# A change to a kernel

A Trainium2 kernel in raw Bass. Each change is traced through the code before it is run; then its result is given, and at the end why.

## The inputs

From the reference program:

~~~python
D_MODEL = 1024
BATCH = 1
SEQ = 256
DEPTH = 1
D_MIX = D_MODEL
ATT_HEADS = 8
HEAD_DIM = 64
D_ATT = ATT_HEADS * HEAD_DIM
CONV_GROUPS = 8
D_CONV = D_MIX - D_ATT
CONV_WIDTH = 31
Q_BLOCK = 128
N_EXPERTS = 32
TOP_K = 4
D_FF = 1024
SWIGLU_LIMIT = 7.0
SWIGLU_ALPHA = 1.702
RMS_EPS = 1e-6
LN_EPS = 1e-5
MASK_VALUE = -1e30
D_IN = 3 * D_ATT + ATT_HEADS + 2 * D_CONV
kernel_name = "hybrid_fox_conformer_moe_layer"
_drawn_inputs = setup_inputs
def setup_inputs(seed: int = 0) -> dict:
    key = jax.random.key(seed)
    ks = jax.random.split(key, 20)
    f32 = jnp.float32
    nrm = lambda k, shape, s: jax.random.normal(k, shape, f32) * s
    return {
        "x": nrm(ks[0], (BATCH, SEQ, D_MODEL), 1.0),
        "norm_mix_g": 1.0 + nrm(ks[1], (D_MODEL,), 0.02),
        "w_in": nrm(ks[2], (D_MODEL, D_IN), D_MODEL ** -0.5),
        "b_f": jax.random.uniform(ks[3], (ATT_HEADS,), f32, 1.0, 5.0),
        "b_glu": nrm(ks[4], (2 * D_CONV,), 0.02),
        "w_dw": nrm(ks[5], (CONV_WIDTH, D_CONV), CONV_WIDTH ** -0.5),
        "b_dw": nrm(ks[6], (D_CONV,), 0.02),
        "ln_g": 1.0 + nrm(ks[7], (D_CONV,), 0.02),
        "ln_b": nrm(ks[8], (D_CONV,), 0.02),
        "w_out": nrm(ks[9], (D_MIX, D_MODEL), D_MIX ** -0.5),
        "norm_ffn_g": 1.0 + nrm(ks[10], (D_MODEL,), 0.02),
        "w_router": nrm(ks[11], (D_MODEL, N_EXPERTS), D_MODEL ** -0.5),
        "b_router": nrm(ks[12], (N_EXPERTS,), 0.01),
        "w_gu": nrm(ks[13], (N_EXPERTS, D_MODEL, 2 * D_FF), D_MODEL ** -0.5),
        "b_gu": nrm(ks[14], (N_EXPERTS, 2 * D_FF), 0.02),
        "w_down": nrm(ks[15], (N_EXPERTS, D_FF, D_MODEL), D_FF ** -0.5),
        "b_down": nrm(ks[16], (N_EXPERTS, D_MODEL), 0.02),
        "norm_final_g": 1.0 + nrm(ks[17], (D_MODEL,), 0.02),
    }
def setup_inputs(seed=0):
    import zlib
    import numpy as np
    out = dict(_drawn_inputs(seed))
    spreads = {}
    factors = {'b_gu': 5.555, 'b_down': 6.379, 'norm_final_g': 2.869}
    for name, (base, spread) in spreads.items():
        noise = np.random.default_rng([zlib.crc32(name.encode()), seed]).standard_normal(out[name].shape)
        drawn = base * np.exp(spread * noise) if base else spread * noise
        out[name] = __import__('jax').numpy.asarray(drawn.astype(out[name].dtype))
    for name, factor in factors.items():
        out[name] = (out[name] * factor).astype(out[name].dtype)
    return out
~~~

## The kernel

This version passes the check below. Parts that the changes do not touch are left out, as marked.

~~~python
from contextlib import ExitStack
import concourse.bass as bass
import numpy as np
from concourse import mybir
F32 = mybir.dt.float32
BF16 = mybir.dt.bfloat16
I32 = mybir.dt.int32
U32 = mybir.dt.uint32
ALU = mybir.AluOpType
ACT = mybir.ActivationFunctionType
AX = mybir.AxisListType
P = 128
# ... lines 13 to 17 left out
LN_EPS = 1e-5
# ... lines 19 to 24 left out
CAP = 64
def hybrid_layer(nc, x, norm_mix_g, w_in, b_f, b_glu, w_dw, b_dw, ln_g, ln_b, w_out, norm_ffn_g,
                 w_router, b_router, w_gu, b_gu, w_down, b_down, norm_final_g, out):
    _, SEQ, D = x.shape
    HEADS = b_f.shape[0]
    D_CONV = b_dw.shape[0]
    D_ATT = D - D_CONV
    DH = D_ATT // HEADS
    TAPS = w_dw.shape[0]
# ... lines 34 to 36 left out
    KB = D // P
    CB = D_CONV // P
# ... lines 39 to 41 left out
    SCALE = float(DH) ** -0.5
# ... lines 43 to 47 left out
    F_COL = 3 * D_ATT
# ... lines 49 to 58 left out
    GROUPS = [(0, [0, 1, 2, 3]), (0, [4, 5, 6, 7])] + [(1, [h, h + 1]) for h in range(0, HEADS, 2)]
    with ExitStack() as ctx:
        def sb(name, shape, dt):
            return ctx.enter_context(nc.sbuf_tensor(name, shape, dt))
        def sem(name):
            return ctx.enter_context(nc.semaphore(name))
        ring = sb("ring", [P, SLOTS * SLOT], F32)
# ... lines 66 to 68 left out
        def unit(n):
            return ring[:, n * UNIT:(n + 1) * UNIT]
# ... lines 71 to 78 left out
        xn_t = unit(14).rearrange("p (k t) -> p k t", k=KB)
        late_probs = blocks(2, 2).rearrange("p (b n) -> p b n", b=2)
        probs_t = blocks(4, 2).rearrange("p (b n) -> p b n", b=2)
        tok_t = blocks(0).rearrange("p (k c) -> p k c", k=KB)
        act_t_flat = blocks(1)
        act_t = act_t_flat.rearrange("p (j n) -> p j n", j=4)
        scatter_sb = [blocks(11)[:, SEQ * n:SEQ * (n + 1)] for n in range(2)]
        bdown_sb = blocks(12, 2)
        ROWS_SLOT, CONV_SLOT, KEYS_SLOT = 1, 7, 8
        vec_rows = unit(2)[0:28, 0:P]
# ... lines 89 to 94 stand in the diff
        ln_tmp = unit(15)[:, 0:CB * SEQ].rearrange("p (c t) -> p c t", c=CB)
        ln_s = unit(15)[:, 5 * SEQ:7 * SEQ].rearrange("p (n t) -> p n t", n=2)
        channel_sum = ln_s[:, 1, :]
        conv_y = blocks(10, 2).rearrange("p (c t) -> p c t", c=CB)
        att_y = blocks(12, 2).rearrange("p (c t) -> p c t", c=CB)
        conv_odd = blocks(12, 2).rearrange("p (c t) -> p c t", c=CB)
        early_probs = blocks(12, 2).rearrange("p (b n) -> p b n", b=2)
        hn_parts = [[blocks(n).bitcast(BF16) for n in at] for at in ((14, 15, 2), (3, 4, 5))]
# ... lines 103 to 107 left out
        bgu_rows = sb("bgu_rows", [P, HALF], F32)
        extra_sel = sb("extra_sel", [P, 2, 2, CAP], F32)
        ident = sb("ident", [P, P], F32)
        ident_b = sb("ident_b", [P, P], BF16)
        causal = sb("causal", [P, P], BF16)
        upto = sb("upto", [P, P], BF16)
        ones_b = sb("ones_b", [P, P], BF16)
        mean_w = sb("mean_w", [P, P], F32)
        count = sb("count", [P, SEQ], F32)
# ... lines 117 to 123 stand in the diff
        stat = sb("stat", [P, 16], F32)
        amax = sb("amax", [P, len(GROUPS), 4], F32)
        asum = sb("asum", [P, len(GROUPS), 4], F32)
        logits = sb("logits", [P, TB, E + 8 - TOP_K], F32)
        others = sb("others", [P, TB, E + 8 - TOP_K], F32)
        top8 = sb("top8", [P, TB, 8], F32)
        weights = sb("weights", [P, TB, E], F32)
        top_s = sb("top_s", [P, 2, TB], F32)
        chosen = sb("chosen", [P, TB, E], F32)
        chosen_b = sb("chosen_b", [P, TB, E], BF16)
        gates = sb("gates", [P, TB, E], F32)
        place = sb("place", [P, TB, E + 1], F32)
        over_f = sb("over_f", [1, 4, E], F32)
        over = sb("over", [1, 2, E], I32)
        over_all = sb("over_all", [1, 1], I32)
        select = sb("select", [P, TB, CAP], BF16)
        weighted = sb("weighted", [P, TB, 2 * CAP], F32)
# ... lines 141 to 147 stand in the diff
        bdown_in, decay_in, result_out = sem("bdown_in"), sem("decay_in"), sem("result_out")
        glu_in = [{name: sem(f"{name}_in{half}") for name in PIECES[:2]} for half in range(2)]
        piece_in = {name: sem(f"{name}_in") for name in PIECES[2:]}
        slot_full = [sem(f"slot_full{s}") for s in range(SLOTS)]
        slots_used, first_unit_used = sem("slots_used"), sem("first_unit_used")
        ident_step, ident_ready, consts_step, consts_ready = sem("ident_step"), sem("ident_ready"), sem("consts_step"), sem("consts_ready")
        count_step, count_ready, aug_zeroed = sem("count_step"), sem("count_ready"), sem("aug_zeroed")
# ... lines 155 to 160 stand in the diff
        ln_step, normed, swish_sig, conv_ready = sem("ln_step"), sem("normed"), sem("swish_sig"), sem("conv_ready")
        scores_done, max_step, max_ready, exp_done, sum_step, probs_ready = sem("scores_done"), sem("max_step"), sem("max_ready"), sem("exp_done"), sem("sum_step"), sem("probs_ready")
        probs_turned, probs_t_ready, att_done, att_copied = sem("probs_turned"), sem("probs_t_ready"), sem("att_done"), sem("att_copied")
        conv_added, h_done, h_copied, h_squared, h_mean, h_root, h_scale = sem("conv_added"), sem("h_done"), sem("h_copied"), sem("h_squared"), sem("h_mean"), sem("h_root"), sem("h_scale")
        h1_copied, h_turned, ht_ready = sem("h1_copied"), sem("h_turned"), sem("ht_ready")
        part_act, part_dve, part_pool, part_last = sem("part_act"), sem("part_dve"), sem("part_pool"), sem("part_last")
        logits_done = sem("logits_done")
        top_step, top_diff, top_exp, gates_ready = sem("top_step"), sem("top_diff"), sem("top_exp"), sem("gates_ready")
        sentinels_ready, logits_scaled, largest_ready, lowest_masked = sem("sentinels_ready"), sem("logits_scaled"), sem("largest_ready"), sem("lowest_masked")
        others_ready, choice_ready, chosen_ready = sem("others_ready"), sem("choice_ready"), sem("chosen_ready")
        places_done, gates_turned, gates_t_ready, place_ready, over_ready = sem("places_done"), sem("gates_turned"), sem("gates_t_ready"), sem("place_ready"), sem("over_ready")
        select_ready, gathered, tok_t_ready = sem("select_ready"), sem("gathered"), sem("tok_t_ready")
        weighted_ready, weighted_turned, scatter_ready = sem("weighted_ready"), sem("weighted_turned"), sem("scatter_ready")
        gate_clamped, up_clamped, sig_ready, glu_ready, act_ready = sem("gate_clamped"), sem("up_clamped"), sem("sig_ready"), sem("glu_ready"), sem("act_ready")
        act_turned, act_t_ready, y_ready, scattered = sem("act_turned"), sem("act_t_ready"), sem("y_ready"), sem("scattered")
        y_last, extra_sel_ready = sem("y_last"), sem("extra_sel_ready")
# ... lines 177 to 184 stand in the diff
        def piece(name):
            return slot_of_piece(name).rearrange("p (k n) -> p k n", k=4 if name.startswith("out") else KB)
        def chunk(s):
            return ring[:, s * SLOT:(s + 1) * SLOT]
        def slot_of_piece(name):
            return chunk(PIECE_SLOT[name])
        def probs(g):
            return (early_probs if g < 2 else late_probs)[:, g % 2, :]
# ... lines 193 to 205 left out
        def _(sp):
            for t in range(TB):
                sp.dma_start(x_sb[:, t, :], x[0, t * P:(t + 1) * P, :]).then_inc(x_in[t], 16)
            at = 0
            for vec, n in ((norm_mix_g, KB), (b_glu, 2 * CB), (b_dw, CB), (ln_g, CB), (ln_b, CB)):
                sp.dma_start(vec_rows[at:at + n, :], vec.rearrange("(a p) -> a p", p=P)).then_inc(vecs_in, 16)
                at += n
            sp.dma_start(gain_rows, norm_ffn_g.rearrange("(m q) -> m q", q=2 * P)).then_inc(vecs_in, 16)
            sp.dma_start(dw_rows, w_dw).then_inc(dw_in, 16)
            for half in range(2):
                for name in PIECES[:2]:
                    c = PIECE_COLS[name] + 256 * half
                    src = w_in[:, c:c + 256].rearrange("(k p) n -> p k n", p=P)
                    sp.dma_start(piece(name)[:, :, 256 * half:256 * half + 256], src).then_inc(glu_in[half][name], 16)
            for name in PIECES[2:]:
                if name.startswith("out"):
                    first = D_ATT if name == "out_conv" else 0
                    src = w_out[first:first + HALF, :].rearrange("(k p) n -> p k n", p=P)
                else:
                    c = PIECE_COLS[name]
                    src = w_in[:, c:c + 512].rearrange("(k p) n -> p k n", p=P)
# ... lines 227 to 233 stand in the diff
                        KEYS_SLOT: ((count_ready, 1), (decay_in, 32), (scores_done, len(GROUPS))),
                        PIECE_SLOT["out_conv"]: ((conv_added, 1),), PIECE_SLOT["out_att"]: ((h_done, 3),)}
            def load_chunk(e, i, s):
                if i < UP_CHUNKS:
# ... lines 238 to 273 left out
            sp.wait_ge(result_out, 16 * HALVES)
        @block.gpsimd
        def _(pool):
            nc.gpsimd.memset(ident[:, :], 0.0).then_inc(ident_step, 1)
# ... lines 278 to 283 stand in the diff
            nc.gpsimd.memset(ident_b[:, :], 0.0).then_inc(consts_step, 1)
            nc.gpsimd.memset(causal[:, :], 0.0).then_inc(consts_step, 1)
            nc.gpsimd.memset(upto[:, :], 1.0).then_inc(consts_step, 1)
            pool.wait_ge(consts_step, 3)
            nc.gpsimd.affine_select(out=ident_b[:, :], in_=ident_b[:, :], compare_op=ALU.not_equal, fill=1.0,
                                    base=0, pattern=[[-1, P]], channel_multiplier=1).then_inc(consts_ready, 1)
            nc.gpsimd.affine_select(out=causal[:, :], in_=causal[:, :], compare_op=ALU.is_ge, fill=MASK_VALUE,
                                    base=0, pattern=[[-1, P]], channel_multiplier=1).then_inc(consts_ready, 1)
            nc.gpsimd.affine_select(out=upto[:, :], in_=upto[:, :], compare_op=ALU.is_ge, fill=0.0,
                                    base=0, pattern=[[1, P]], channel_multiplier=-1).then_inc(consts_ready, 1)
            pool.wait_ge(consts_ready, 5)
            nc.gpsimd.iota(count_i, pattern=[[1, SEQ]], base=1, channel_multiplier=0).then_inc(count_step, 1)
# ... lines 296 to 313 left out
            nc.gpsimd.tensor_tensor(hn_parts[0][2], hn[0], hn_parts[0][1], ALU.subtract).then_inc(part_pool, 1)
            pool.wait_ge(h_done, 3)
            nc.gpsimd.memset(bdown_sb, 0.0).then_inc(moe_zeroed, 1)
            pool.wait_ge(logits_done, TB)
# ... lines 318 to 324 stand in the diff
            act.wait_ge(ident_ready, 1)
            nc.scalar.activation(stat[:, 15:16], ident[:, 0:1], ACT.Sqrt)
            for t in range(TB):
                act.wait_ge(x_in[t], 16)
                mean_square(x_sb[:, t, :], xn[:, t, :], stat[:, t:t + 1], x_squared)
                act.wait_ge(x_mean, t + 1)
# ... lines 331 to 340 stand in the diff
            act.wait_ge(fg_step, 1)
            nc.scalar.activation(fg[:, 2, :], fg[:, 1, :], ACT.Exp).then_inc(decay_exp, 1)
            act.wait_ge(fg_step, 2)
            nc.scalar.activation(fg[:, 4, :], fg[:, 3, :], ACT.Ln).then_inc(decay_exp, 1)
            act.wait_ge(cols_ready, 2)
            act.wait_ge(pads_ready, 1)
            for c in range(CB):
                act.wait_ge(proj_done, 2 + c)
                nc.scalar.activation(conv_y[:, c, :], work[:, (1 + c) % 4, SEQ:2 * SEQ], ACT.Sigmoid,
                                     bias=cols[:, B_G + c:B_G + c + 1])
                nc.scalar.activation(u_pad[:, c, PAD:PAD + SEQ], work[:, (1 + c) % 4, 0:SEQ], ACT.Identity,
                                     bias=cols[:, B_A + c:B_A + c + 1]).then_inc(proj_copied, 1)
# ... lines 353 to 355 left out
                nc.scalar.activation(conv_odd[:, c, :], u_pad[:, c, 1:1 + SEQ], ACT.Copy, scale=dw_cols[:, c, 1:2]).then_inc(taps_started, 1)
            act.wait_ge(decay_ready, 2)
            act.wait_ge(aug_zeroed, 4)
            act.dma_start(q_aug[DH:DH + 1, :, :], fg[:, 2, :]).then_inc(decay_in, 16)
            act.dma_start(k_aug[DH + 1:DH + 2, :, :], fg[:, 3, :]).then_inc(decay_in, 16)
            def split_heads(n):
                dst, first = (q_aug if n < 8 else k_aug), 4 * (n % 2)
                act.wait_ge(proj_done, n)
                for odd in range(2):
                    h = first + odd
                    done = nc.scalar.activation(
                        dst[0:DH, h:h + 3:2, :],
                        work[DH * odd:DH * odd + DH, BANK_OF[n], :].rearrange("p (c t) -> p c t", c=2), ACT.Copy)
                done.then_inc(proj_copied, 1)
# ... lines 370 to 373 left out
            def copy_values(n):
                act.wait_ge(proj_done, n)
                nc.scalar.activation(v_sb[:, n - 10, :], work[:, BANK_OF[n], :], ACT.Copy).then_inc(proj_copied, 1)
# ... lines 377 to 407 stand in the diff
            copy_output(0)
            for g in range(4, len(GROUPS)):
                exps(g)
# ... lines 411 to 418 left out
            def cast_first_part(t, cut):
                act.wait_ge(h_scale, t + 1)
                nc.scalar.activation(hn_parts[t][0][:, cut], hn[t][:, cut], ACT.Copy, scale=stat[:, 14 + t:15 + t]).then_inc(part_act, 1)
            def cast_second_part(t, cut, rests):
                act.wait_ge(part_dve, rests)
                nc.scalar.activation(hn_parts[t][1][:, cut], hn[t][:, cut], ACT.Copy).then_inc(part_act, 1)
# ... lines 425 to 445 left out
            nc.scalar.activation(gates_t[0:E, :], work[0:E, TURN_BANK, 0:SEQ], ACT.Copy).then_inc(gates_t_ready, 1)
            def expert_pass(n):
# ... lines 448 to 450 left out
                nc.scalar.activation(act_t_flat, work[:, GATE_BANK, :], ACT.Copy).then_inc(act_t_ready, 1)
            def copy_scatter(pair, buffer, rows, scattered_before):
# ... lines 453 to 455 left out
                nc.scalar.activation(scatter_sb[buffer][0:rows, :], work[0:rows, TURN_BANK, 0:TB * P], ACT.Copy).then_inc(scatter_ready, 1)
# ... lines 457 to 482 left out
            for t in range(TB):
                for h in range(2):
                    act.wait_ge(scattered, total * (HALVES * (SEQ // CAP - 1)) + (HALVES * (PAIRS - 1) + 2 * t + h + 1))
# ... lines 486 to 490 left out
        def _(dve):
            V = nc.vector
            def inv_rms(n, src, mid, into, squared_sem, mean_sem, root_sem, scale_sem, roots_before=0):
                dve.wait_ge(squared_sem, n + 1)
                V.tensor_scalar(mid[0], src, 1.0 / D, RMS_EPS, ALU.mult, ALU.add).then_inc(mean_sem, 1)
# ... lines 496 to 498 left out
            def inv_rms_of_halves(n, squared_before, first, second, partial, mid, into, squared_sem, mean_sem, root_sem, scale_sem,
                                  roots_before=0):
                dve.wait_ge(squared_sem, squared_before + 1)
                V.tensor_scalar(partial, first, 1.0 / D, RMS_EPS, ALU.mult, ALU.add).then_inc(mean_sem, 1)
                dve.wait_ge(mean_sem, squared_before + 1)
                dve.wait_ge(squared_sem, squared_before + 2)
                V.tensor_scalar(mid[0], second, 1.0 / D, partial, ALU.mult, ALU.add).then_inc(mean_sem, 1)
# ... lines 506 to 511 stand in the diff
                V.tensor_scalar(xn[:, t, :], x_sb[:, t, :], stat[:, 6 + t:7 + t], None, ALU.mult).then_inc(xn_ready, 1)
            dve.wait_ge(cols_ready, 1)
            for n in range(4):
                t, g = n // 2, n % 2
                dve.wait_ge(xn_turned, n + 1)
                V.tensor_tensor(xn_t[:, 4 * g:4 * g + 4, t * P:(t + 1) * P], work[:, n, :].rearrange("p (k t) -> p k t", k=4),
                                cols[:, G_MIX + 4 * g:G_MIX + 4 * g + 4].unsqueeze(2).to_broadcast([P, 4, P]),
                                ALU.mult).then_inc(xnt_ready, 1)
            dve.wait_ge(proj_copied, 1)
            V.scalar_tensor_tensor(fg[:, 1, :], fg[:, 0, :], -1.0, fg[:, 0, :], ALU.mult, ALU.min).then_inc(fg_step, 1)
            dve.wait_ge(decay_exp, 1)
            V.tensor_scalar(fg[:, 3, :], fg[:, 2, :], 1.0, None, ALU.add).then_inc(fg_step, 1)
            dve.wait_ge(decay_exp, 2)
            V.scalar_tensor_tensor(fg[:, 5, :], fg[:, 0, :], 0.0, fg[:, 4, :], ALU.min, ALU.subtract).then_inc(fg_step, 1)
            V.memset(fg[:, 1, :], 1.0).then_inc(fg_step, 1)
            dve.wait_ge(fg_step, 4)
            V.tensor_tensor_scan(fg[:, 4, :], fg[:, 1, :], fg[:, 5, :], 0.0, ALU.mult, ALU.add).then_inc(fg_step, 1)
            dve.wait_ge(fg_step, 5)
            V.tensor_scalar(fg[:, 2, :], fg[:, 4, :], 1.0 / SCALE, None, ALU.mult).then_inc(decay_ready, 1)
            V.tensor_scalar(fg[:, 3, :], fg[:, 4, :], -1.0 / SCALE, None, ALU.mult).then_inc(decay_ready, 1)
            V.memset(channel_sum, 0.0).then_inc(sum_cleared, 1)
            dve.wait_ge(sum_cleared, 1)
            def glu(c):
                dve.wait_ge(proj_copied, c + 2)
# ... lines 536 to 541 stand in the diff
                for j in range(FIRST, TAPS):
                    acc = (conv_y if (j - FIRST) % 2 == 0 else conv_odd)[:, c, :]
                    if j >= FIRST + 2:
                        dve.wait_ge(tap_done, c * OPS + (j - FIRST - 1))
                    V.scalar_tensor_tensor(acc, u_pad[:, c, j:j + SEQ], dw_cols[:, c, j:j + 1], acc, ALU.mult, ALU.add)\
# ... lines 547 to 568 stand in the diff
                n = len(heads)
                dve.wait_ge(exp_done, g + 1)
                V.reciprocal(asum[:, g, 0:n], asum[:, g, 0:n]).then_inc(sum_step, 1)
                dve.wait_ge(sum_step, g + 1)
                view = probs(g).rearrange("p (n w) -> p n w", w=w)
                V.tensor_tensor(view, view, asum[:, g, 0:n].unsqueeze(2).to_broadcast([P, n, w]), ALU.mult)\
                    .then_inc(probs_ready, 1)
            def copy_turned(g):
                dve.wait_ge(probs_turned, g + 1)
# ... lines 578 to 604 stand in the diff
                    row_max(g)
                if g <= len(GROUPS):
                    normalise(g - 1)
                if g > 3:
                    copy_turned(g - 2)
# ... lines 610 to 615 left out
            def copy_h_turned(t, g):
                dve.wait_ge(h_turned, 2 * t + g + 1)
                V.tensor_tensor(h_t[t][:, 4 * g:4 * g + 4, :], work[:, HT_BANKS[t][g], :].rearrange("p (k t) -> p k t", k=4),
                                cols[:, G_FFN + 4 * g:G_FFN + 4 * g + 4].unsqueeze(2).to_broadcast([P, 4, P]),
                                ALU.mult).then_inc(ht_ready, 1)
            def less_first_part(t, cut, casts):
                dve.wait_ge(part_act, casts)
                V.scalar_tensor_tensor(hn[t][:, cut], hn[t][:, cut], stat[:, 14 + t:15 + t], hn_parts[t][0][:, cut],
                                       ALU.mult, ALU.subtract).then_inc(part_dve, 1)
            def third_part(t, cut, casts):
                dve.wait_ge(part_act, casts)
                V.tensor_tensor(hn_parts[t][2][:, cut], hn[t][:, cut], hn_parts[t][1][:, cut], ALU.subtract).then_inc(part_last, 1)
            whole, halves = slice(0, D), (slice(0, HALF), slice(HALF, D))
            def choose():
                for t in range(TB):
                    dve.wait_ge(logits_done, t + 1)
                    V.scalar_tensor_tensor(logits[:, t, 0:E], work[:, LOGITS_BANKS[t], 0:E], stat[:, 14 + t:15 + t], br_row[:, :],
                                           ALU.mult, ALU.add).then_inc(logits_scaled, 1)
# ... lines 634 to 655 left out
            V.tensor_copy(interleaved(hn[0]), neighbours(resid[:, 0, :])).then_inc(h_copied, 1)
# ... lines 657 to 660 left out
            for half in (slice(0, HALF), slice(HALF, D)):
                dve.wait_ge(h_done, 2 + half.start // HALF)
                V.tensor_copy(interleaved(hn[1][:, half]), neighbours(resid[:, 1, half])).then_inc(h1_copied, 1)
            copy_h_turned(1, 0)
            dve.wait_ge(h_squared, 2)
            V.tensor_scalar(stat[:, 1:2], stat[:, 9:10], 1.0 / D, RMS_EPS, ALU.mult, ALU.add).then_inc(h_mean, 1)
            dve.wait_ge(h_mean, 2)
            dve.wait_ge(h_squared, 3)
            V.tensor_scalar(stat[:, 11:12], stat[:, 0:1], 1.0 / D, stat[:, 1:2], ALU.mult, ALU.add).then_inc(h_mean, 1)
# ... lines 670 to 678 left out
            V.tensor_tensor(place[:, :, 0:E], work[:, TURN_BANK, 0:TB * E].rearrange("p (t e) -> p t e", t=TB), chosen[:, :, :],
                            ALU.mult).then_inc(place_ready, 1)
            dve.wait_ge(place_ready, 1)
            def select_tokens(e, r, g):
                dve.wait_ge(gathered, g)
                for t in range(TB):
                    done = V.tensor_scalar(select[:, t, :], count[:, bass.ds(r * CAP, CAP)], place[:, t, bass.ds(e, 1)], None,
                                           ALU.is_equal)
                done.then_inc(select_ready, 1)
            def weigh_tokens(e, r, parity, turned_before):
                if turned_before is not None:
                    dve.wait_ge(weighted_turned, turned_before)
                for t in range(TB):
                    done = V.tensor_scalar(weighted[:, t, parity * CAP:(parity + 1) * CAP], count[:, bass.ds(r * CAP, CAP)],
                                           place[:, t, bass.ds(e, 1)], gates[:, t, bass.ds(e, 1)], ALU.is_equal, ALU.mult)
                done.then_inc(weighted_ready, 1)
            def expert_pass(n):
# ... lines 696 to 700 left out
                V.tensor_tensor(sig_h, sig_h, gate_h, ALU.mult).then_inc(glu_ready, 1)
                dve.wait_ge(glu_ready, n + 1)
                dve.wait_ge(up_clamped, n + 1)
                V.scalar_tensor_tensor(gate_h.rearrange("p (b j) -> p j b", b=4), up_h.rearrange("p (j b) -> p j b", b=4), 1.0,
                                       sig_h.rearrange("p (j b) -> p j b", b=4), ALU.add, ALU.mult).then_inc(act_ready, 1)
            def copy_tokens(g):
                dve.wait_ge(gathered, g + 1)
                V.tensor_tensor(tok_t, work[:, OUT_BANK, :].rearrange("p (k c) -> p k c", k=KB),
                                cols[:, G_FFN:G_FFN + KB].unsqueeze(2).to_broadcast([P, KB, CAP]), ALU.mult).then_inc(tok_t_ready, 1)
# ... lines 710 to 732 left out
            def extra(e, r, o):
# ... lines 734 to 736 left out
                V.tensor_copy(extra_sel[:, :, :, :].rearrange("p u h c -> p (u h) c"),
                              ident[:, bass.ds(4 * e, 4)].unsqueeze(2).to_broadcast([P, 4, CAP])).then_inc(extra_sel_ready, 1)
# ... lines 739 to 743 left out
            for t in range(TB):
# ... lines 745 to 747 left out
                for h in range(2):
                    half = slice(h * HALF, (h + 1) * HALF)
                    V.scalar_tensor_tensor(result[:, t, half], resid[:, t, half], stat[:, 10 + t:11 + t], final_gain[:, half],
                                           ALU.mult, ALU.mult).then_inc(result_ready, 1)
        @block.tensor
        def _(pe):
            def mm(out_, lhsT, rhs, start, stop):
                return nc.tensor.matmul(out_, lhsT, rhs, start=start, stop=stop, skip_group_check=True)
            def keep_warm(n, out_):
# ... lines 757 to 763 stand in the diff
                for j in range(4):
                    last = nc.tensor.transpose(work[:, n, j * P:(j + 1) * P], xn[:, t, (4 * g + j) * P:(4 * g + j + 1) * P], ident[:, :])
                last.then_inc(xn_turned, 1)
            def start_with_x(t, h):
                return mm(resid[:, t, h * HALF:(h + 1) * HALF], ident[:, :], x_sb[:, t, h * HALF:(h + 1) * HALF], True, False)
            pe.wait_ge(x_in[0], 16)
            start_with_x(0, 0)
            start_with_x(0, 1)
            turn_normed(0)
            turn_normed(1)
# ... lines 774 to 787 stand in the diff
            def columns(bank, at, name, c):
                for kb in range(KB):
                    last = mm(work[:, bank, at:at + SEQ], piece(name)[:, kb, c * P:(c + 1) * P], xn_t[:, kb, :], kb == 0, kb == KB - 1)
                return last
            start_with_x(1, 0)
            start_with_x(1, 1).then_inc(x_added, 1)
# ... lines 794 to 808 stand in the diff
                if n % 2 == 0:
                    arrived(name)
                pe.wait_ge(proj_copied, n - 4)
# ... lines 812 to 835 stand in the diff
                    mm(work[:, bank, n * w:n * w + keys], q_aug[:, h, qb * P:(qb + 1) * P], k_aug[:, h, 0:keys], True, False)
                    last = mm(work[:, bank, n * w + qb * P:n * w + keys], ident_b[:, :], causal[:, :], False, True)
                last.then_inc(scores_done, 1)
            def turn(g):
                pe.wait_ge(probs_ready, g + 1)
# ... lines 841 to 853 stand in the diff
                for h in heads:
                    to = work[DH * (h % 2):DH * (h % 2) + DH, O_BANK, (h // 2) * P:(h // 2 + 1) * P]
                    for s in range(qb + 1):
                        last = mm(to, v_sb[:, s, h * DH:(h + 1) * DH], probs_t[:, g % 2, b * P:(b + 1) * P], s == 0, s == qb)
                        b += 1
                last.then_inc(att_done, 1)
            def project(name, t, h, blocks=range(4)):
                for kb in blocks:
                    last = mm(resid[:, t, h * HALF:(h + 1) * HALF],
# ... lines 863 to 886 stand in the diff
                for _ in range(count_):
                    name, t, h = fill.pop(0)
                    if (name, t, h) == ("out_att", 0, 0):
# ... lines 890 to 910 left out
            def turn_h(t, g):
                if t == 0:
                    pe.wait_ge(h_copied, 1)
                    pe.wait_ge(exp_done, len(GROUPS))
# ... lines 915 to 935 left out
            pe.wait_ge(probs_t_ready, len(GROUPS))
            route(0, range(0, KB // 2))
            turn_h(1, 1)
            route(0, range(KB // 2, KB)).then_inc(logits_done, 1)
# ... lines 940 to 942 left out
            route(1, range(KB // 2, KB)).then_inc(logits_done, 1)
# ... lines 944 to 1084 left out
~~~

## The check

Each version is built for the chip and then run in the instruction-level simulator with its race detector on. The run must end, and the outputs must be finite and agree with the reference within bounds. A version can fail by a data race, a semaphore race, a deadlock, NaN or inf, wrong values, a read of memory that it has not written, or a refusal by the build. The simulator fills memory that was never written with NaN and refuses most reads of bytes that still belong to an earlier tile.

## Change 1, to the kernel above

~~~diff
--- before.py
+++ after.py
@@ -89,6 +89,8 @@
         gain_rows = unit(2)[0:KB // 2, P:P + 2 * P]
         dw_rows = unit(2)[0:TAPS, 3 * P:3 * P + D_CONV]
         fg = unit(16)[0:HEADS, 0:6 * SEQ].rearrange("p (n t) -> p n t", n=6)
+        f_parts = unit(15)[:, 7 * SEQ:8 * SEQ]
+        wf_sb = unit(16)[:, 7 * SEQ:8 * SEQ].rearrange("p (k h) -> p k h", k=KB)
         count_i = unit(16)[:, 6 * SEQ:7 * SEQ].bitcast(I32)
         v_sb = blocks(0, 2).rearrange("p (s n) -> p s n", s=TB)
         u_pad = unit(15)[:, 0:CB * (SEQ + PAD)].rearrange("p (c t) -> p c t", c=CB)
@@ -117,7 +119,7 @@
         cols = sb("cols", [P, 36], F32)
         dw_cols = sb("dw_cols", [P, CB, TAPS], F32)
         G_MIX, B_A, B_G, B_DW, LN_G, LN_B, G_FFN = 0, 8, 12, 16, 20, 24, 28
-        wf_sb = sb("wf_sb", [P, KB, HEADS], F32)
+        f_sum = sb("f_sum", [P, HEADS], F32)
         bf_col = sb("bf_col", [HEADS, 1], F32)
         wr_sb = sb("wr_sb", [P, KB, E], F32)
         br_row = sb("br_row", [P, E], F32)
@@ -141,7 +143,7 @@
         resid = ctx.enter_context(nc.psum_tensor("resid", [P, TB, D], F32))
         work = ctx.enter_context(nc.psum_tensor("work", [P, 4, 512], F32))
         GATE_BANK, UP_BANK, TURN_BANK, OUT_BANK = range(4)
-        S_BANKS, T_BANK, O_BANK = (2, 1), 3, 0
+        S_BANKS, T_BANK, O_BANK = (2, 3, 1, 2, 1, 2), 3, 0
         x_in = [sem(f"x_in{t}") for t in range(TB)]
         vecs_in, dw_in, wf_in, bf_in = sem("vecs_in"), sem("dw_in"), sem("wf_in"), sem("bf_in")
         bgu_in, router_in, final_gain_in = sem("bgu_in"), sem("router_in"), sem("final_gain_in")
@@ -155,6 +157,7 @@
         pads_ready, moe_zeroed = sem("pads_ready"), sem("moe_zeroed")
         x_squared, x_mean, x_root, x_scale, xn_ready = sem("x_squared"), sem("x_mean"), sem("x_root"), sem("x_scale"), sem("xn_ready")
         vecs_turned, cols_ready, xn_turned, xnt_ready, x_added = sem("vecs_turned"), sem("cols_ready"), sem("xn_turned"), sem("xnt_ready"), sem("x_added")
+        wf_zeroed, f_sum_ready, f_done, f_copied, taps_turned = sem("wf_zeroed"), sem("f_sum_ready"), sem("f_done"), sem("f_copied"), sem("taps_turned")
         proj_done, proj_copied, u_ready = sem("proj_done"), sem("proj_copied"), sem("u_ready")
         taps_started, sum_cleared, tap_done, fg_step, decay_exp, decay_ready = sem("taps_started"), sem("sum_cleared"), sem("tap_done"), sem("fg_step"), sem("decay_exp"), sem("decay_ready")
         mean_done, centred, squared, squares_summed, var_done, var_ready, root_ready = sem("mean_done"), sem("centred"), sem("squared"), sem("squares_summed"), sem("var_done"), sem("var_ready"), sem("root_ready")
@@ -177,8 +180,8 @@
         o_squared, o_mean, o_root, o_scale, result_ready = sem("o_squared"), sem("o_mean"), sem("o_root"), sem("o_scale"), sem("result_ready")
         FIRST = 2
         OPS = TAPS - FIRST + 2
-        BANK_OF = {n: (n - 1) % 4 for n in range(1, 10)} | {10: 1, 11: 3}
-        MEAN_BANK, VAR_BANK = 2, 0
+        BANK_OF = {n: (n - 1) % 4 for n in range(1, 10)} | {10: 1, 11: 0}
+        LN_BANK = 2
         HALVES = 2 * TB
         HT_BANKS = ((1, 2), (0, 1))
         LOGITS_BANKS = (3, 2)
@@ -227,7 +230,7 @@
                 sp.dma_start(piece(name), src).then_inc(piece_in[name], 16)
                 if name == "q":
                     sp.dma_start(bgu_rows[:, :], b_gu.rearrange("e (r n) -> (e r) n", n=HALF)).then_inc(bgu_in, 16)
-            released = {ROWS_SLOT: ((vecs_turned, 1),),
+            released = {ROWS_SLOT: ((vecs_turned, 1), (taps_turned, 1)),
                         PIECE_SLOT["glu_a"]: ((proj_done, 5),), PIECE_SLOT["glu_g"]: ((proj_done, 5),), PIECE_SLOT["q"]: ((proj_done, 7),),
                         PIECE_SLOT["k"]: ((proj_done, 9),), PIECE_SLOT["v"]: ((proj_done, 11),),
                         CONV_SLOT: ((proj_done, 11), (conv_ready, 1)),
@@ -278,6 +281,7 @@
             pool.wait_ge(ident_step, 1)
             nc.gpsimd.affine_select(out=ident[:, :], in_=ident[:, :], compare_op=ALU.not_equal, fill=1.0,
                                     base=0, pattern=[[-1, P]], channel_multiplier=1).then_inc(ident_ready, 1)
+            nc.gpsimd.memset(wf_sb[:, :, :], 0.0).then_inc(wf_zeroed, 1)
             nc.gpsimd.memset(u_pad[:, :, 0:PAD], 0.0).then_inc(pads_ready, 1)
             nc.gpsimd.memset(mean_w[:, :], 1.0 / D_CONV).then_inc(consts_ready, 1)
             nc.gpsimd.memset(ones_b[:, :], 1.0).then_inc(consts_ready, 1)
@@ -318,7 +322,8 @@
             nc.gpsimd.memset(gates_t, 0.0).then_inc(moe_zeroed, 1)
         @block.scalar
         def _(act):
-            act.dma_start(wf_sb[:, :, :], w_in[:, F_COL:F_COL + HEADS].rearrange("(k p) n -> p k n", p=P)).then_inc(wf_in, 16)
+            act.wait_ge(wf_zeroed, 1)
+            act.dma_start(wf_sb[:, :, 0:HEADS], w_in[:, F_COL:F_COL + HEADS].rearrange("(k p) n -> p k n", p=P)).then_inc(wf_in, 16)
             act.dma_start(bf_col[:, :], b_f.rearrange("(a b) -> a b", b=1)).then_inc(bf_in, 16)
             def mean_square(src, junk, into, done):
                 nc.scalar.activation(junk, src, ACT.Square, accum_out=into).then_inc(done, 1)
@@ -331,10 +336,13 @@
                 nc.scalar.activation(stat[:, 4 + t:5 + t], stat[:, 2 + t:3 + t], ACT.Sqrt).then_inc(x_root, 1)
             act.wait_ge(vecs_turned, 1)
             nc.scalar.activation(cols[:, :], work[:, 3, 0:36], ACT.Copy).then_inc(cols_ready, 1)
-            nc.scalar.activation(dw_cols[:, :, :], work[:, 3, 64:64 + 32 * CB].rearrange("p (c j) -> p c j", c=CB)[:, :, 0:TAPS],
-                                 ACT.Copy).then_inc(cols_ready, 1)
             act.dma_start(wr_sb[:, :, :].rearrange("p (m b) n -> p m (b n)", b=2), w_router.rearrange("(m p b) n -> p m (b n)", p=P, b=2)).then_inc(router_in, 16)
             act.dma_start(br_row[:, :], b_router.partition_broadcast(P)).then_inc(router_in, 16)
+            act.wait_ge(f_done, 1)
+            nc.scalar.activation(f_parts, work[:, 0, 0:SEQ], ACT.Copy).then_inc(f_copied, 1)
+            act.wait_ge(taps_turned, 1)
+            nc.scalar.activation(dw_cols[:, :, :], work[:, 3, 0:32 * CB].rearrange("p (c j) -> p c j", c=CB)[:, :, 0:TAPS],
+                                 ACT.Copy).then_inc(cols_ready, 1)
             act.wait_ge(proj_done, 1)
             act.wait_ge(bf_in, 16)
             nc.scalar.activation(fg[:, 0, :], work[0:HEADS, 0, 0:SEQ], ACT.Identity, bias=bf_col[:, :]).then_inc(proj_copied, 1)
@@ -377,31 +385,29 @@
             def exps(g):
                 heads = GROUPS[g][1]
                 act.wait_ge(max_ready, g + 1)
-                if g == 2:
-                    act.wait_ge(proj_done, 11)
                 if g >= 4:
                     act.wait_ge(probs_turned, g - 1)
                 w = 512 // len(heads)
                 for n in range(len(heads)):
-                    done = nc.scalar.activation(probs(g)[:, n * w:(n + 1) * w], work[:, S_BANKS[g % 2], n * w:(n + 1) * w],
+                    done = nc.scalar.activation(probs(g)[:, n * w:(n + 1) * w], work[:, S_BANKS[g], n * w:(n + 1) * w],
                                                 ACT.Exp, scale=SCALE, bias=amax[:, g, n:n + 1], accum_out=asum[:, g, n:n + 1])
                 done.then_inc(exp_done, 1)
             def copy_output(qb):
                 act.wait_ge(att_done, 2 if qb == 0 else len(GROUPS))
                 nc.scalar.activation(att_y[:, :, qb * P:(qb + 1) * P], work[:, O_BANK, :].rearrange("p (k t) -> p k t", k=4),
                                      ACT.Copy).then_inc(att_copied, 1)
+            exps(0)
+            exps(1)
             act.wait_ge(centred, 1)
             nc.scalar.activation(ln_tmp, conv_y, ACT.Square).then_inc(squared, 1)
+            copy_values(10)
             act.wait_ge(var_ready, 1)
             nc.scalar.activation(ln_s[:, 1, :], ln_s[:, 0, :], ACT.Sqrt).then_inc(root_ready, 1)
-            copy_values(10)
             act.wait_ge(normed, 1)
             for c in range(CB):
                 done = nc.scalar.activation(ln_tmp[:, c, :], conv_y[:, c, :], ACT.Sigmoid,
                                             scale=cols[:, LN_G + c:LN_G + c + 1], bias=cols[:, LN_B + c:LN_B + c + 1])
             done.then_inc(swish_sig, 1)
-            exps(0)
-            exps(1)
             copy_values(11)
             exps(2)
             exps(3)
@@ -506,6 +512,8 @@
                 dve.wait_ge(root_sem, n + 1 + roots_before)
                 V.reciprocal(into, mid[1]).then_inc(scale_sem, 1)
                 dve.wait_ge(scale_sem, n + 1)
+            dve.wait_ge(ident_ready, 1)
+            V.tensor_reduce(f_sum[:, :], ident[:, :].rearrange("p (i h) -> p h i", i=4)[:, 0:HEADS, :], AX.X, ALU.add).then_inc(f_sum_ready, 1)
             for t in range(TB):
                 inv_rms(t, stat[:, t:t + 1], (stat[:, 2 + t:3 + t], stat[:, 4 + t:5 + t]), stat[:, 6 + t:7 + t],
                         x_squared, x_mean, x_root, x_scale)
@@ -536,6 +544,15 @@
                 V.tensor_tensor(u_pad[:, c, PAD:PAD + SEQ], u_pad[:, c, PAD:PAD + SEQ], conv_y[:, c, :], ALU.mult)\
                     .then_inc(u_ready, 1)
                 dve.wait_ge(u_ready, c + 1)
+            def row_max(g):
+                heads = GROUPS[g][1]
+                w = 512 // len(heads)
+                dve.wait_ge(scores_done, g + 1)
+                V.reduce_max(amax[:, g, 0:len(heads)], work[:, S_BANKS[g], :].rearrange("p (n w) -> p n w", w=w),
+                             AX.X).then_inc(max_step, 1)
+                dve.wait_ge(max_step, g + 1)
+                V.tensor_scalar(amax[:, g, 0:len(heads)], amax[:, g, 0:len(heads)], -SCALE, None, ALU.mult)\
+                    .then_inc(max_ready, 1)
             glu(0)
             for c in range(CB):
                 dve.wait_ge(taps_started, 2 * c + 2)
@@ -547,22 +564,16 @@
                         .then_inc(tap_done, 1)
                     if j == TAPS // 2 and c + 1 < CB:
                         glu(c + 1)
+                    if (c, j) == (CB - 1, TAPS - 6):
+                        row_max(0)
                 dve.wait_ge(tap_done, c * OPS + OPS - 2)
                 V.tensor_tensor(conv_y[:, c, :], conv_y[:, c, :], conv_odd[:, c, :], ALU.add).then_inc(tap_done, 1)
                 dve.wait_ge(tap_done, c * OPS + OPS - 1)
                 V.tensor_tensor(channel_sum, channel_sum, conv_y[:, c, :], ALU.add).then_inc(tap_done, 1)
+            row_max(1)
             dve.wait_ge(mean_done, 1)
-            V.tensor_tensor(conv_y, conv_y, work[:, MEAN_BANK, 0:SEQ].unsqueeze(1).to_broadcast([P, CB, SEQ]), ALU.subtract)\
+            V.tensor_tensor(conv_y, conv_y, work[:, LN_BANK, 0:SEQ].unsqueeze(1).to_broadcast([P, CB, SEQ]), ALU.subtract)\
                 .then_inc(centred, 1)
-            def row_max(g):
-                heads = GROUPS[g][1]
-                w = 512 // len(heads)
-                dve.wait_ge(scores_done, g + 1)
-                V.reduce_max(amax[:, g, 0:len(heads)], work[:, S_BANKS[g % 2], :].rearrange("p (n w) -> p n w", w=w),
-                             AX.X).then_inc(max_step, 1)
-                dve.wait_ge(max_step, g + 1)
-                V.tensor_scalar(amax[:, g, 0:len(heads)], amax[:, g, 0:len(heads)], -SCALE, None, ALU.mult)\
-                    .then_inc(max_ready, 1)
             def normalise(g):
                 heads = GROUPS[g][1]
                 w = 512 // len(heads)
@@ -578,27 +589,27 @@
                 if g >= 2:
                     dve.wait_ge(att_done, g - 1)
                 V.tensor_copy(probs_t[:, g % 2, :], work[:, T_BANK, :]).then_inc(probs_t_ready, 1)
+            normalise(0)
             dve.wait_ge(squared, 1)
             V.tensor_reduce(channel_sum, ln_tmp.rearrange("p c t -> p t c"), AX.X, ALU.add).then_inc(squares_summed, 1)
+            normalise(1)
             dve.wait_ge(var_done, 1)
-            V.tensor_scalar(ln_s[:, 0, :], work[:, VAR_BANK, 0:SEQ], LN_EPS, None, ALU.add).then_inc(var_ready, 1)
+            V.tensor_scalar(ln_s[:, 0, :], work[:, LN_BANK, SEQ:2 * SEQ], LN_EPS, None, ALU.add).then_inc(var_ready, 1)
             dve.wait_ge(root_ready, 1)
             V.reciprocal(ln_s[:, 0, :], ln_s[:, 1, :]).then_inc(ln_step, 1)
             dve.wait_ge(ln_step, 1)
             V.tensor_tensor(conv_y, conv_y, ln_s[:, 0, :].unsqueeze(1).to_broadcast([P, CB, SEQ]), ALU.mult)\
                 .then_inc(normed, 1)
-            row_max(0)
-            row_max(1)
-            dve.wait_ge(swish_sig, 1)
             for c in range(CB):
+                if c == 0:
+                    dve.wait_ge(normed, 1)
+                    dve.wait_ge(swish_sig, 1)
                 V.tensor_scalar(conv_y[:, c, :], conv_y[:, c, :], cols[:, LN_G + c:LN_G + c + 1],
                                 cols[:, LN_B + c:LN_B + c + 1], ALU.mult, ALU.add).then_inc(ln_step, 1)
             dve.wait_ge(ln_step, 1 + CB)
             V.tensor_tensor(conv_y, conv_y, ln_tmp, ALU.mult).then_inc(conv_ready, 1)
-            normalise(0)
-            normalise(1)
+            copy_turned(0)
             row_max(2)
-            copy_turned(0)
             copy_turned(1)
             for g in range(3, len(GROUPS) + 2):
                 if g < len(GROUPS):
@@ -757,7 +768,7 @@
                 for _ in range(n):
                     mm(out_, ident[:, :], ident[:, :], True, True)
             pe.wait_ge(ident_ready, 1)
-            keep_warm(5, resid[:, 0, 0:P])
+            keep_warm(8, resid[:, 0, 0:P])
             def turn_normed(n):
                 t, g = n // 2, n % 2
                 pe.wait_ge(xn_ready, t + 1)
@@ -774,14 +785,10 @@
             pe.wait_ge(vecs_in, 16 * 6)
             nc.tensor.transpose(work[:, 3, 0:28], vec_rows, ident[0:28, 0:28])
             for b in range(2):
-                nc.tensor.transpose(work[:, 3, G_FFN + b:G_FFN + KB:2], gain_rows[:, b:2 * P:2], ident[0:KB // 2, 0:KB // 2])
-            pe.wait_ge(dw_in, 16)
-            for c in range(CB):
-                last = nc.tensor.transpose(work[:, 3, 64 + 32 * c:64 + 32 * c + TAPS], dw_rows[:, c * P:(c + 1) * P],
-                                           ident[0:TAPS, 0:TAPS])
+                last = nc.tensor.transpose(work[:, 3, G_FFN + b:G_FFN + KB:2], gain_rows[:, b:2 * P:2], ident[0:KB // 2, 0:KB // 2])
             last.then_inc(vecs_turned, 1)
             turn_normed(2)
-            pe.wait_ge(cols_ready, 2)
+            pe.wait_ge(cols_ready, 1)
             turn_normed(3)
             def arrived(name):
                 pe.wait_ge(piece_in[name], 16)
@@ -794,15 +801,28 @@
             pe.wait_ge(xnt_ready, 4)
             pe.wait_ge(wf_in, 16)
             for kb in range(KB):
-                last = mm(work[0:HEADS, 0, 0:SEQ], wf_sb[:, kb, :], xn_t[:, kb, :], kb == 0, kb == KB - 1)
-            last.then_inc(proj_done, 1)
+                i = kb % 4
+                last = mm(work[32 * i:32 * i + 32, 0, 0:SEQ], wf_sb[:, kb, :], xn_t[:, kb, :], kb < 4, kb >= 4)
+            last.then_inc(f_done, 1)
+            pe.wait_ge(dw_in, 16)
             for c in range(CB):
+                last = nc.tensor.transpose(work[:, 3, 32 * c:32 * c + TAPS], dw_rows[:, c * P:(c + 1) * P], ident[0:TAPS, 0:TAPS])
+            last.then_inc(taps_turned, 1)
+            def add_f_parts():
+                pe.wait_ge(f_sum_ready, 1)
+                pe.wait_ge(f_copied, 1)
+                mm(work[0:HEADS, 0, 0:SEQ], f_sum[:, :], f_parts, True, True).then_inc(proj_done, 1)
+            for c in range(CB):
+                if c == 2:
+                    pe.wait_ge(cols_ready, 2)
                 if c == 3:
                     pe.wait_ge(proj_copied, 1)
                 for at, name in ((0, "glu_a"), (SEQ, "glu_g")):
                     if c % 2 == 0:
                         pe.wait_ge(glu_in[c // 2][name], 16)
                     last = columns(BANK_OF[2 + c], at, name, c)
+                    if (c, name) == (0, "glu_a"):
+                        add_f_parts()
                 last.then_inc(proj_done, 1)
             for n in range(6, 10):
                 name = "q" if n < 8 else "k"
@@ -812,24 +832,16 @@
                 columns(BANK_OF[n], 0, name, 2 * (n % 2))
                 last = columns(BANK_OF[n], SEQ, name, 2 * (n % 2) + 1)
                 last.then_inc(proj_done, 1)
-            def channel_mean(bank):
-                return mm(work[:, bank, 0:SEQ], mean_w[:, :], channel_sum, True, True)
+            def channel_mean(at):
+                return mm(work[:, LN_BANK, at:at + SEQ], mean_w[:, :], channel_sum, True, True)
             def values(n, blocks):
                 for kb in blocks:
                     last = mm(work[:, BANK_OF[n], :], xn_t[:, kb, (n - 10) * P:(n - 9) * P], piece("v")[:, kb, :], kb == 0, kb == KB - 1)
                 return last
-            arrived("v")
-            pe.wait_ge(proj_copied, 6)
-            values(10, range(0, 3))
-            pe.wait_ge(consts_ready, 5)
-            pe.wait_ge(tap_done, CB * OPS)
-            pe.wait_ge(proj_copied, 7)
-            channel_mean(MEAN_BANK).then_inc(mean_done, 1)
-            values(10, range(3, KB)).then_inc(proj_done, 1)
             def scores(g):
                 qb, heads = GROUPS[g]
-                bank, w = S_BANKS[g % 2], 512 // len(heads)
-                if g >= 2:
+                bank, w = S_BANKS[g], 512 // len(heads)
+                if g >= 4:
                     pe.wait_ge(exp_done, g - 1)
                 keys = (qb + 1) * P
                 for n, h in enumerate(heads):
@@ -841,13 +853,15 @@
                 if g >= 1:
                     pe.wait_ge(probs_t_ready, g)
                 else:
-                    pe.wait_ge(proj_copied, 11)
+                    pe.wait_ge(exp_done, 2)
                 for b in range(4):
                     last = nc.tensor.transpose(work[:, T_BANK, b * P:(b + 1) * P], probs(g)[:, b * P:(b + 1) * P], ident[:, :])
                 last.then_inc(probs_turned, 1)
             def weigh_values(g):
                 qb, heads = GROUPS[g]
                 pe.wait_ge(probs_t_ready, g + 1)
+                if g == 0:
+                    pe.wait_ge(proj_copied, 11)
                 if g == 2:
                     pe.wait_ge(att_copied, 1)
                 b = 0
@@ -863,24 +877,35 @@
                               (conv_y if name == "out_conv" else att_y)[:, kb, t * P:(t + 1) * P],
                               piece(name)[:, kb, h * HALF:(h + 1) * HALF], False, False)
                 return last
+            arrived("v")
+            pe.wait_ge(proj_copied, 6)
+            values(10, range(0, 3))
+            pe.wait_ge(decay_in, 32)
+            pe.wait_ge(proj_copied, 8)
+            scores(0)
+            pe.wait_ge(proj_copied, 9)
+            scores(1)
+            values(10, range(3, 5))
+            pe.wait_ge(consts_ready, 5)
+            pe.wait_ge(tap_done, CB * OPS)
+            pe.wait_ge(exp_done, 1)
+            channel_mean(0).then_inc(mean_done, 1)
+            values(10, range(5, KB)).then_inc(proj_done, 1)
+            values(11, range(0, 3))
             pe.wait_ge(squares_summed, 1)
-            pe.wait_ge(proj_copied, 9)
-            channel_mean(VAR_BANK).then_inc(var_done, 1)
-            pe.wait_ge(decay_in, 32)
-            pe.wait_ge(centred, 1)
-            scores(0)
+            channel_mean(SEQ).then_inc(var_done, 1)
+            values(11, range(3, KB)).then_inc(proj_done, 1)
+            turn(0)
             pe.wait_ge(proj_copied, 10)
-            scores(1)
-            values(11, range(KB)).then_inc(proj_done, 1)
             scores(2)
-            turn(0)
+            turn(1)
+            weigh_values(0)
+            pe.wait_ge(var_ready, 1)
+            scores(3)
+            weigh_values(1)
             pe.wait_ge(conv_ready, 1)
             arrived("out_conv")
             project("out_conv", 0, 0, range(0, 2))
-            weigh_values(0)
-            turn(1)
-            scores(3)
-            weigh_values(1)
             fill = [("out_conv", 0, 1), ("out_att", 0, 0), ("out_att", 0, 1), ("out_conv", 1, 0), ("out_conv", 1, 1)]
             arrived("out_att")
             def fill_in(count_):
~~~

### Trace

1. Hunks in order.
   - Aliases `f_parts` (unit 15, columns 7*SEQ to 8*SEQ) and `wf_sb` (unit 16, same columns).
   - `f_sum` replaces the old `wf_sb` allocation.
   - `S_BANKS` becomes six entries, (2,3,1,2,1,2).
   - Five semaphores are added.
   - `BANK_OF[11]` becomes 0, and `LN_BANK` is 2.
   - The slot 1 release gains `taps_turned`.
   - Pool zeroes `wf_sb`.
   - ACT loads `wf_sb` after that, copies `f_parts`, and copies the taps later.
   - ACT `exps` loses a wait, and exps(0)/(1) move before the square.
   - DVE builds `f_sum`, moves `row_max(0)` into the taps, and reorders normalisation.
   - PE splits the vector and tap transposes, packs the forget projection, and reorders scores, values and the means.

2. Aliases. `xn_t` fills unit 14 as 8*256 = 2048 columns, so a unit is 2048 wide. `u_pad`, `ln_tmp` (0 to 1024) and `ln_s` (1280 to 1792) lie below 1792 if PAD is at most 192, and 31 taps need far less. `fg` takes 0 to 1536 and `count_i` 1536 to 1792 of unit 16. `wf_sb` is 256 columns viewed as 8 by 32. Slots 7 and 8 cover units 14 to 17; their releases wait for `proj_done` 11 and for all `scores_done`, both after PE's reads of the new views. Some ring aliases are left out and are not guessed at.

3. Who writes all of `wf_sb`? Pool's memset increments `wf_zeroed`; ACT waits for it, and the DMA fills columns 0:HEADS. PE waits for `wf_in` 16. The other 24 columns are zero, so the [128,32] stationary operand is fully written.

4. Packed projection. For kb = 0 the output is partitions 0:32 with start; kb = 3 gives 96:128 with start; kb = 4 returns to 0:32 without start; kb = 7 ends at 96:128. Can one start erase another group's bits? The Trainium skill, "PSUM — Partial Sum Buffer", says the zero region is bank times written quadrant, so the four groups are independent. They are column tiles, which that page allows in one bank. All 128 partitions are written before ACT's `f_parts` copy, after `f_done`.

5. Sum of parts. `f_sum[p,h]` is the sum over i of ident[p, 32i+h], which is 1 exactly when p mod 32 = h. The matmul therefore adds four partitions per head, K = 128, M = 8, into bank 0. It waits for `f_sum_ready` and `f_copied`, so ACT has left bank 0. It increments `proj_done` to 1, ahead of c = 0's increment to 2. The c = 3 projection reuses bank 0 after `proj_copied` 1.

6. Taps in bank 3. `turn_normed(3)` used that bank; PE has waited for `xnt_ready` 4. Transposes land at 0, 32, 64 and 96, each 31 wide, and ACT reads the same view. The next writer of bank 3 is n = 4 at c = 2, which waits for `cols_ready` 2. The earlier transposes (columns 0 to 35) were read before `cols_ready` 1, which PE waited for before `turn_normed(3)`. `dw_rows` stays protected by `taps_turned`. No wait cycle: ACT waits for `f_done`, which needs only `cols_ready` 1, and the taps need only `dw_in`.

7. Scores(0) now stands before `pe.wait_ge(consts_ready, 5)`, yet reads `ident_b` and `causal`. Is that a race? Scores(0) waits for `decay_in` 32. ACT issued those DMAs after `aug_zeroed` 4. The printed DVE and PE work has no aug zeroing, and Pool's lines up to the count iota have none either, so it falls in Pool's left-out lines, after Pool's own `pool.wait_ge(consts_ready, 5)`. That chain orders the constants before the DMAs and before scores(0).

8. Head data. n = 6 and 8 give q and k for heads 0 to 3; n = 7 and 9 give heads 4 to 7. `proj_copied` is 6 after n = 6 and 9 after n = 9. Scores(0) waits for 8 and takes bank 2 (n = 7, copied). Scores(1) waits for 9 and takes bank 3 (n = 8, copied). Values(10) stays open in bank 1, which neither touches.

9. `early_probs` and `conv_odd` are both blocks(12,2). Can exps(0) overwrite live taps? Probs(0) covers the first 512 columns, channels 0 and 1. Exps(0) needs `max_ready` 1, produced at c = 3, j = 25; both merges were waited for through `tap_done` before their channel sums. Probs(1) covers channels 2 and 3, and `row_max(1)` follows the wait on the last merge, count 4*OPS - 1. The overlap is closed.

10. LN bank 2. Mean waits for `exp_done` 1, so the scores(0) readers are finished. Variance starts at column 256 and clears the bank's bits, but `squares_summed` follows `squared` and `centred`, so the mean was consumed. Scores(3) takes bank 2 after `var_ready`. Scores(2) takes bank 1 after `proj_copied` 10. Scores(4), bank 1, waits for `exp_done` 3; scores(5), bank 2, waits for 4. Each is the count of the previous owner.

11. Banks 0 and 3. Values(11) starts in bank 0 after `proj_copied` 9. Weigh(0) writes bank 0 after `proj_copied` 11, which also covers `v_sb`. Turn(0) writes bank 3 after `exp_done` 2, so scores(1) is consumed; turn(1) waits for `probs_t_ready` 1.

12. The wait on `proj_done` 11 removed from exps(2) is still present in ACT's `copy_values(11)` just before it.

13. Cycles. DVE stops at c = 3, j = 25 for scores(0), which needs projections, splits and decay but no later tap. PE then waits for `tap_done` 4*OPS and `exp_done` 1; DVE reaches the former before `row_max(1)`, and ACT the latter from `max_ready` 1. ACT exps(1) uses `max_ready` 2 after scores(1), already issued. Then `mean_done`, `centred`, `squared`, `normalise(1)`, `var_done`, `var_ready`, `normed`, `swish_sig` and `conv_ready` follow. `copy_values(10)` stands between `squared` and the root, and `proj_done` 10 needs no later wait. DVE `copy_turned(0)` gets `probs_turned` 1, `row_max(2)` gets scores(2), and `copy_turned(1)` gets turn(1), all issued by PE before weigh(1). PE waits for `conv_ready` only after them. No cycle appears.

14. The riskiest new access is exps(0) writing over `conv_odd` mid-convolution, closed by the merge's `tap_done` wait ahead of `max_ready`. The next is the early read of `causal`, closed by `decay_in` through `aug_zeroed`. Printed lines leave no fault; left-out ring aliases remain the doubt. The forecast is a pass.

Verdict before the run: it passes the check (chance of passing: 88 in 100).

### Result

The version passed the check.

## Why change 1 passed

A near version failed with a data race:

~~~text
RaceCondition: Single-core race (core 0)
WRITE(ring) without proper synchronization with prior op WRITE(ring) that updates dw_in to 16, but this WRITE only waited on dw_in >= 0. Both are SDMA packets (numbered per (queue, engine) ring, over the whole run, in the order their producers registered them): prior is packets on HWDGE queue of SP (qSPDynamicHW) engines 0 (#8 on engine 0); current is packets on HWDGE queue of SP (qSPDynamicHW) engines 0,1,2,3,4,5,6,7,8,9,10,11,12,13,14,15 (#20 on engine 0): the two DMAs spray these bytes over their engines differently (or the simulator does not know which engine moves which byte of one of the [cut]
[cut]
~~~

From that version to this one:

~~~diff
--- before.py
+++ after.py
@@ -231,5 +231,5 @@
                 if name == "q":
                     sp.dma_start(bgu_rows[:, :], b_gu.rearrange("e (r n) -> (e r) n", n=HALF)).then_inc(bgu_in, 16)
-            released = {ROWS_SLOT: ((vecs_turned, 1),),
+            released = {ROWS_SLOT: ((vecs_turned, 1), (taps_turned, 1)),
                         PIECE_SLOT["glu_a"]: ((proj_done, 5),), PIECE_SLOT["glu_g"]: ((proj_done, 5),), PIECE_SLOT["q"]: ((proj_done, 7),),
                         PIECE_SLOT["k"]: ((proj_done, 9),), PIECE_SLOT["v"]: ((proj_done, 11),),
~~~

The easiest break is the refill of ring slot 1. `dw_rows` lies in `unit(2)`, and `ROWS_SLOT` is 1.

Before the change, PE ran `pe.wait_ge(dw_in, 16)` and all tap transposes ahead of `last.then_inc(vecs_turned, 1)`. That one count therefore showed that all seven row loads (six on `vecs_in`, one on `dw_in`) had landed and been read. The change moves the wait and the transposes behind the forget projection, so `vecs_turned` now covers only `vec_rows` and `gain_rows`. `(taps_turned, 1)` in `released` restores the lost order: the tap load reaches 16, PE transposes, `taps_turned` rises, and SP refills.

The near version lacked it. Its message names the prior write as the one "that updates dw_in to 16" and says that the later SP write "only waited on dw_in >= 0". The later write is likely an expert weight chunk; the message does not name it, and its issue lines are left out.

The prior write sits on engine 0 alone. That agrees with the Trainium skill, "DMA: Bandwidth & Descriptors": 31 rows give k = 1. The same page supplies the deciding rule: the same queue does not order two DMAs; the completion semaphore does. PE's later reads of `dw_rows` were exposed in the same way (not run).

On a chip. No chip run of this version is shown, and a pass in the simulator leaves that open.

The trace in hindsight. The forecast was right. Step 6 decided the tested risk, but in one clause, "`dw_rows` stays protected by `taps_turned`". It did not say that `vecs_turned` had lost the `dw_in` wait, and step 14 ranked `conv_odd` and `causal` higher.

Step 7 rests on left-out lines: the place of the `aug_zeroed` increments is inferred. Step 2 leaves PAD and other ring aliases unseen. The pass settles these doubts for the simulator's checks, along with the cycle search of step 13. The counts of steps 8 to 11 agree with the code.

To carry over. When a reader of a staged buffer moves behind a later semaphore increment, check that the refill of its slot also waits for the new increment, since the old one no longer implies that the load has landed or been read.
